# A change to a kernel

A Trainium2 kernel in raw Bass. Each change is traced through the code before it is run; then its result is given, and at the end why.

## The inputs

From the reference program:

~~~python
D_MODEL = 1024
BATCH = 1
SEQ = 1024
DEPTH = 1
DEC_BATCH = 8
DEC_SEQ = 4
PAST_LEN = 1024
PAGE_SIZE = 128
A_HEAD_DIM = 64
A_WIDTH = D_MODEL // 2
A_HEADS = A_WIDTH // A_HEAD_DIM
A_GROUPS = 2
A_HPG = A_HEADS // A_GROUPS
A_STATE = 64
A_CONV = 4
A_CONV_DIM = A_WIDTH + 2 * A_GROUPS * A_STATE
A_CHUNK = 128
B_CH = 16
B_WIDTH = D_MODEL // 2
B_GROUPS = B_WIDTH // B_CH
B_STATE = 64
C_HEAD_DIM = 64
C_WIDTH = D_MODEL // 2
C_HEADS = C_WIDTH // C_HEAD_DIM
C_KV_HEADS = 2
C_GQA = C_HEADS // C_KV_HEADS
C_KV_WIDTH = C_KV_HEADS * C_HEAD_DIM
WINDOW = 128
REL_BUCKETS = 32
REL_MAX_DIST = 128
D_FF = -(-8 * D_MODEL // (3 * 256)) * 256
N_BRANCH = 3
EPS = 1e-6
OFF_Z = 0
OFF_XBC = OFF_Z + A_WIDTH
OFF_DT = OFF_XBC + A_CONV_DIM
OFF_U = OFF_DT + A_HEADS
OFF_Q = OFF_U + B_WIDTH
OFF_K = OFF_Q + C_WIDTH
OFF_V = OFF_K + C_KV_WIDTH
OFF_GATE = OFF_V + C_KV_WIDTH
IN_COLS = OFF_GATE + N_BRANCH * D_MODEL
kernel_name = 'hybrid_ssd_s5_swa_step'
~~~

The reference program's inputs, by name, type and shape:

~~~text
x_prompt: float32 [1, 1024, 1024]
x_sample: float32 [8, 4, 1024]
state_ssd: float32 [1, 8, 8, 64, 64]
state_conv: float32 [1, 8, 3, 768]
state_s5_re: float32 [1, 8, 32, 64]
state_s5_im: float32 [1, 8, 32, 64]
cache_k: float32 [1, 8, 128, 2, 64]
cache_v: float32 [1, 8, 128, 2, 64]
norm1_w: float32 [1, 1024]
w_in: float32 [1, 1024, 5640]
conv_w: float32 [1, 4, 768]
conv_b: float32 [1, 768]
ssd_a_log: float32 [1, 8]
ssd_dt_bias: float32 [1, 8]
ssd_d: float32 [1, 8]
ssd_norm_w: float32 [1, 512]
s5_lam_re: float32 [1, 32, 64]
s5_lam_im: float32 [1, 32, 64]
s5_log_dt: float32 [1, 32]
s5_b_re: float32 [1, 32, 64, 16]
s5_b_im: float32 [1, 32, 64, 16]
s5_c_re: float32 [1, 32, 16, 64]
s5_c_im: float32 [1, 32, 16, 64]
s5_d: float32 [1, 32, 16]
s5_w_glu: float32 [1, 512, 1024]
attn_sinks: float32 [1, 8]
w_br_a: float32 [1, 512, 1024]
w_br_b: float32 [1, 512, 1024]
w_br_c: float32 [1, 512, 1024]
w_out: float32 [1, 1024, 1024]
norm2_w: float32 [1, 1024]
w_ffn_up: float32 [1, 1024, 5632]
w_ffn_down: float32 [1, 2816, 1024]
rel_bias: float32 [32, 8]
final_norm_w: float32 [1024]
~~~

## The kernel

This version passes the check below. Parts that the changes do not touch are left out, as marked.

~~~python
from collections import namedtuple
from contextlib import ExitStack
import math
import numpy as np
import concourse.bass as bass
from concourse import mybir
F32 = mybir.dt.float32
F32R = mybir.dt.float32r
BF16 = mybir.dt.bfloat16
ACT = mybir.ActivationFunctionType
ALU = mybir.AluOpType
AX = mybir.AxisListType
P = 128
D = 1024
SEQ = 1024
NSEQ, DSEQ = 8, 4
SMP = NSEQ * DSEQ
T = SEQ + SMP
KD = D // P
# ... lines 20 to 23 left out
HD = 64
DFF = 2816
# ... lines 26 to 47 left out
def used_columns(u):
    for p, nf in enumerate(FFN_PASSES):
# ... lines 50 to 52 left out
HALF = T // 2
CHUNK = HALF // 2
UP_PAIRS = DFF // P - 1
DOWN_TILES = [4, 6, 6, 6]
PAIRS = UP_PAIRS + 4 * len(DOWN_TILES)
# ... lines 58 to 63 stand in the diff
def order_of(x):
    return LAST_ORDER if x == PAIRS - 1 else ORDER
def done_count(x, product):
    return 7 * x + order_of(x).index(product) + 1
def depth(x):
    return 4 if x < UP_PAIRS else DOWN_TILES[(x - UP_PAIRS) // 4] // 2
# ... lines 70 to 117 left out
def build(nc, io):
# ... lines 119 to 123 left out
    SC = UO + CH
    top = ExitStack()
    ps_all = top.enter_context(nc.psum_tensor("ps", [P, 8, 512], F32))
    acc = [ps_all[:, n, :] for n in range(3)]
    bank = [ps_all[:, n, :] for n in range(8)]
    def sb(stack, name, shape, dt=F32):
        return stack.enter_context(nc.sbuf_tensor(name, shape, dt))
    def sem(name):
        return top.enter_context(nc.semaphore(name))
    HH = sb(top, "HH", [P, KD, T], F32R)
    HL = sb(top, "HL", [P, KD, T], F32R)
    WRAW = sb(top, "WRAW", [P, 2, 1024])
    WH = sb(top, "WH", [P, 2, 1024], F32R)
    WL = sb(top, "WL", [P, 2, 1024], F32R)
    GT = sb(top, "GT", [P, T])
# ... lines 139 to 145 left out
    def prm(name, a=0, n=None):
        at, width = PCOL[name]
        return PRM[:, at + a:at + (width if n is None else a + n)]
    IDENT = prm("ident")
# ... lines 150 to 204 left out
    DTT = sb(pdt, "DTT", [P, 10, 9, 8])
# ... lines 206 to 214 left out
    pd = ExitStack()
# ... lines 216 to 258 left out
    p2.close()
    p5 = ExitStack()
    SOP = sb(p5, "SOP", [P, 12, T], F32R)
    X1 = sb(p5, "X1", [P, KD, T])
    SQ5 = sb(p5, "SQ5", [P, T])
# ... lines 264 to 270 stand in the diff
    sb(p5, "padSTG", [P, 11 * T + 2 * T])
    STG = sb(p5, "STG", [P, STAGE, T], F32R)
    SAB = sb(p5, "SAB", [P, 2, HALF])
    FODD = sb(p5, "FODD", [P, T])
    RB = sb(p5, "RB", [P, 4, HALF])
    p5.close()
    p5 = ExitStack()
    sb(p5, "padFS", [P, 20 * T])
    FS = sb(p5, "FS", [P, 3, 384])
    p5.close()
    def dma_sem(name):
        return sem("dma_" + name)
    Count = namedtuple("Count", "sem base")
    def after(eng, count, value):
        eng.wait_ge(count.sem, count.base + value)
    et_half, vn_half = sem("exp_acum_half"), sem("v_new_half")
    conv_last, yn_ok = sem("conv_last_tap"), sem("y_a_normed")
# ... lines 288 to 294 stand in the diff
    SFN = {}
    def SF(name):
        return SP_[:, SFN.setdefault(name, len(SFN)), :]
    def conv_finish(dve, stt, i):
        dve.wait_ge(th_ok, i + 1)
        stt(PX[:, i, :], TH[:, i % 2, :], 1.0, CV[:, i % 2, :], ALU.add, ALU.mult).then_inc(xbc_ok, 1)
    def softplus_and_cumsum(dve, do, sync, tt, ts, stt):
# ... lines 302 to 305 left out
        do(tt(f(0)[:, 0:8, :], bank[3][:, 0:64].rearrange("p (a b) -> p a b", b=8),
              bc(prm("dt_bias").unsqueeze(1), [P, 8, 8]), ALU.add))
# ... lines 308 to 334 left out
        tt(f(6), f(5), bc(DTT[:, 9, 0, :].unsqueeze(1), [P, 9, 8]), ALU.mult).then_inc(ap_ok, 1)
# ... lines 336 to 338 left out
    pn_root, pn_rc, pn_rs = sem("norm_chunk_root_done"), sem("norm_chunk_rstd"), sem("norm_chunk_rstd_spread")
# ... lines 340 to 362 left out
    s_out = dma_sem("outputs")
# ... lines 364 to 388 left out
    s_x1s, s_x1c = Count(s_hot, 32), [Count(s_par, 16), Count(s_bc, 32), Count(s_ust, 64)]
    s_x1l = [Count(s_ks, 16), Count(s_vc, 16), Count(s_kt, 16)]
    s_wr = [Count(s, 16) for s in s_rawx]
    s_fst, s_fsl = [Count(s_xc[0], 64), Count(s_xc[1], 64), Count(s_xc[2], 128), Count(s_scv, 16)], Count(s_x[7], 32)
    s_fop = [Count(s_x[k], 32) for k in range(7)]
    wt_ok, wh_ok, wl_ok = Count(den_ok, 1), Count(us_ok, 1), Count(ar_ok, 1)
    pd, ar_used, dr = Count(bias_mm, 2), Count(step_ok, 1), Count(sem("quadrant_made"), 0)
    dd, si_ok = Count(den_inv, 1), Count(mag_ok, 1)
# ... lines 397 to 402 stand in the diff
    chain, row_tile = sem("dve_chain"), sem("row_tile_done")
    cn_sq, cn_add = sem("late_square_done"), sem("late_square_added")
    cn_used = sem("chunk_rstd_used")
    uscr = nc.dram_tensor("u_scratch", (512, T), F32, kind="Internal").ap()
# ... lines 407 to 417 left out
    def bc(a, shape):
        return a.broadcast_to(shape)
    def x1_wait(stage):
        def wait(eng, k):
            for n in range(3):
                eng.wait_ge(acc_free[n], TILE0[stage] + k + 1)
        return wait
    NORMS = [
        dict(src=lambda k: X0[:, k, :], hf=HF, weight="norm1"),
        None,
        dict(tiles=6, width=D, src=lambda k: X1[:, k, :], source_ready=x1_wait("out"), sq=[SQ5, GT], acc=AC5,
# ... lines 429 to 434 left out
    def norm_squares_act(q, beside=None):
        m = NORMS[q]
        for k in range(m["tiles"]):
# ... lines 438 to 441 left out
            nc.scalar.activation(m["sq"][k % 2][:], m["src"](k), ACT.Square).then_inc(sq_done, 1)
# ... lines 443 to 446 left out
    def y_square_act(j):
        nc.scalar.wait_ge(ya_ok, j + 1)
        nc.scalar.activation(PX[:, 8:12, y_cols(j)], PX[:, 0:4, y_cols(j)], ACT.Square).then_inc(pq_done, 1)
# ... lines 450 to 461 left out
    def y_roots_act():
        for n in range(3):
            mean = y_spread_at(n)[:, 0:CHUNKS[n][1]]
            nc.scalar.wait_ge(rs_sq, n + 1)
            nc.scalar.activation(mean, mean, ACT.Ln, bias=prm("eps")).then_inc(log_ok, 1)
        for n in range(3):
            mean = y_spread_at(n)[:, 0:CHUNKS[n][1]]
            nc.scalar.wait_ge(log_ok, n + 1)
            nc.scalar.activation(mean, mean, ACT.Exp, scale=-0.5).then_inc(rs_all, 1)
# ... lines 471 to 504 left out
    def x_first_square(eng, k):
        eng.wait_ge(x_loaded(0, k), 16)
        if k % 2 == 0:
            nc.scalar.activation(x_square_at(0, k), X0[:, k, 0:384], ACT.Square).then_inc(pq_done, 1)
# ... lines 509 to 533 left out
                last = nc.tensor.matmul(x_sums_at(0)[:, j:j + 1], x_square_at(0, k)[:, P * j:P * j + P], prm("ones", 0, 1),
                                        start=(k == 1 and j == 0), stop=k == KD - 1, skip_group_check=True)
# ... lines 536 to 543 left out
    def x_root_act(n):
        nc.scalar.wait_ge(pn_sum, n + 1)
        parts = [(P, 3 * n, 3 * n + 3)] if n < 2 else [(P, 6, 8), (SMP, 8, 9)]
        for rows, a, b in parts:
            nc.scalar.activation(RC[0:rows, a:b], x_sums_at(n)[0:rows, a - 3 * n:b - 3 * n], ACT.Sqrt,
                                 bias=prm("eps")[0:rows], scale=1.0 / D).then_inc(pn_root, 1)
# ... lines 550 to 553 left out
        for rows, a, b in parts:
# ... lines 555 to 582 left out
    def x_split_act(i0, i1):
        for i in range(i0, i1):
# ... lines 585 to 587 left out
            nc.scalar.copy(HH[:, k, c0:c0 + w], x_full(i)[:, 0:w]).then_inc(h_hi, 1)
# ... lines 589 to 594 left out
    def chunk_squares_act(q, n):
        m = NORMS[q]
        c0, w = CHUNKS[n]
        t0 = TILE0[m["stage"]]
        for k in LATE:
            nc.scalar.wait_ge(acc_free[n], t0 + k + 1)
            if n == 0:
                nc.scalar.wait_ge(sq_used, SQ_BASE[q] + k - 1)
            nc.scalar.activation(m["sq"][k % 2][:, c0:c0 + w], X1[:, k, c0:c0 + w], ACT.Square).then_inc(cn_sq, 1)
    def chunk_root_act(q, n):
        nc.scalar.wait_ge(pn_sum, 3 * (q - 1) + n + 1)
        parts = [(P, 3 * n, 3 * n + 3)] if n < 2 else [(P, 6, 8), (SMP, 8, 9)]
        for rows, a, b in parts:
            nc.scalar.activation(RC[0:rows, a:b], chunk_sums_at(n, q)[0:rows, a - 3 * n:b - 3 * n], ACT.Sqrt,
                                 bias=prm("eps")[0:rows], scale=1.0 / D).then_inc(pn_root, 1)
    def chunk_add_dve(q, n):
        m, dve = NORMS[q], nc.vector
        c0, w = CHUNKS[n]
        t0 = TILE0[m["stage"]]
        for k in LATE:
            dve.wait_ge(acc_done[n], t0 + k + 1)
# ... lines 616 to 626 left out
    def chunk_recip_dve(q, n):
# ... lines 628 to 630 left out
        for rows, a, b in parts:
            dve.reciprocal(RC[0:rows, a:b], RC[0:rows, a:b]).then_inc(pn_rc, 1)
# ... lines 633 to 639 left out
    def chunk_spread_pe(q, n):
# ... lines 641 to 647 left out
        last.then_inc(pn_rs, 1)
    def pool_low(q, i):
        return q == 2 and i % 3 == 1
    def low_wait(eng, q, i):
        by_pool = sum(pool_low(q, x) for x in range(i + 1))
        eng.wait_ge(h_lo, HF_BASE[q] + i + 1 - by_pool)
        if by_pool:
            eng.wait_ge(h_lo_pool, by_pool)
# ... lines 656 to 664 left out
    def norm_split_dve(q, i0=0, i1=3 * KD):
        m, dve = NORMS[q], nc.vector
        for i in range(i0, i1):
            n, k = divmod(i, KD)
            c0, w = CHUNKS[n]
            dve.wait_ge(pn_rs, 3 + n + 1)
# ... lines 671 to 681 left out
    def norm_split_act(q, beside=None, i0=0, i1=3 * KD):
        m, b = NORMS[q], HF_BASE[q]
        for i in range(i0, i1):
# ... lines 685 to 687 left out
            nc.scalar.copy(HH[:, k, c0:c0 + w], m["src"](k)[:, c0:c0 + w]).then_inc(h_hi, 1)
            if beside is not None:
                beside(i)
    def y_dst(j):
        return PU[:, j, :] if j < 4 else PX[:, j - 4, :]
    ATTN_STEPS = [*range(NBLK), None, *range(NBLK, 2 * NBLK)]
# ... lines 694 to 705 stand in the diff
        if u == FFN:
            flat = RINGB[:].rearrange("p a b -> p (a b)")
            return flat[:, 0:1024], flat[:, 1024:2048]
        if u == FFN + 1:
            return SOP[:, 10, 0:1024], SOP[:, 11, 0:1024]
# ... lines 711 to 713 left out
    def ring(g):
        n = depth(g // 7) * P
        s = g % RING
        both = (WH[:, s, :] if s < 2 else WL[:, s - 2, :] if s < 4 else
                RINGB[:, 2 * s - 8:2 * s - 6, :].rearrange("p a b -> p (a b)"))
        return both[:, 0:n], both[:, 512:512 + n]
# ... lines 720 to 733 left out
    def quad(product):
        return ps_all[:, QUAD[product]:QUAD[product] + 2, 0:CHUNK]
    def by_chunk(a):
        return a.rearrange("p (c w) -> p c w", c=2)
# ... lines 738 to 747 left out
    LOWER, UPPER = slice(0, HALF), slice(HALF, T)
    def moving(x, product, k, c):
        cols = slice(CHUNK * c, CHUNK * c + CHUNK)
        if x >= UP_PAIRS:
            d = (x - UP_PAIRS) // 4
            t = f_tile(F_AT[d][ORDER.index(product)] + k)
            return t[:, LOWER][:, cols], t[:, UPPER][:, cols]
        if product in (5, 6, 7):
            return [a[:, k, cols] for a in s_rows(product - 5)]
        at, half = {1: (0, LOWER), 2: (4, LOWER), 4: (4, UPPER), 3: (0, UPPER)}[product]
        return HH[:, at + k, half][:, cols], HL[:, at + k, half][:, cols]
# ... lines 759 to 772 left out
    def down_quadrant(m, t, n):
        return X1[:, 2 * m + n, (LOWER, UPPER)[t]]
    block = top.enter_context(nc.Block())
    @block.sync
    def _(sp):
        def first_weights(u):
            if u >= 4:
                sp.wait_ge(split_ok, u - 3 if u < 6 else u - 1)
            if u in (2, 3):
                sp.dma_start(WXR[:, u - 2, :], io["w"][u]).then_inc(s_rawx[u - 2], 16)
            else:
                sp.dma_start(WRAW[:, u % 2, :], io["w"][u]).then_inc(s_raw[u % 2], 16)
        def x_chunk(n, ks=range(KD)):
            c0, w = CHUNKS[n]
            for k in ks:
                sp.dma_start(X0[:, k, c0:c0 + w], io["x"][k][:, c0:c0 + w]).then_inc(x_loaded(n, k), 16)
# ... lines 789 to 796 left out
        sp.dma_start(BC[:], io["bc"]).then_inc(s_bc, 16)
        sp.dma_start(S0[:], io["s0"]).then_inc(s_bc, 16)
# ... lines 799 to 878 left out
        sp.wait_ge(s_out, 16 * 8)
        sp.dma_start(KS[:, :, 0:P], io["ks"]).then_inc(s_ks, 16)
        sp.dma_start(VC[:], io["vc"]).then_inc(s_vc, 16)
        weights_of(UNIT0["branch"] + 2, FFN + 2)
        def raw_load(x):
# ... lines 884 to 886 left out
            if x < UP_PAIRS:
# ... lines 888 to 890 left out
                sp.dma_start(dst[:], io["w"][u:u + 2].rearrange("a p n -> p a n")).then_inc(s.sem, 16)
# ... lines 892 to 894 left out
            while left:
# ... lines 896 to 899 left out
                sp.dma_start(dst[:, :, at * P:(at + n) * P],
                             io["w"][u:u + 2].rearrange("a p n -> p a n")[:, :, (f - f0) * P:(f - f0 + n) * P]).then_inc(s.sem, 16)
# ... lines 902 to 904 left out
        for k in range(LATE[0]):
            for n in range(3):
                sp.wait_ge(acc_free[n], TILE0["out"] + k + 1)
            sp.dma_start(xscr[k], X1[:, k, :]).then_inc(s_x1s.sem, 16)
        for n, (c0, w) in enumerate(CHUNKS):
            sp.wait_ge(acc_free[n], TILE0["out"] + KD)
            sp.dma_start(xscr[LATE[0]:KD].rearrange("k p t -> p k t")[:, :, c0:c0 + w],
                         X1[:, LATE[0]:KD, c0:c0 + w]).then_inc(s_x1c[n].sem, 16)
# ... lines 913 to 918 left out
        def x1_load(j):
            sp.dma_start(X1[:, j, :], xscr[j]).then_inc(s_x1l[(0, 1, 1, 2)[j // 2]].sem, 16)
# ... lines 921 to 950 left out
        for x in range(UP_PAIRS, PAIRS):
# ... lines 952 to 973 left out
            if (d, m) == (0, 2):
                after(sp, s_fsl, 16 * 7)
                for i in range(4):
                    f_load(1, i, done_count(UP_PAIRS, ORDER[i]))
# ... lines 978 to 984 left out
                f_load(2, 6, done_count(x, ORDER[4]))
            if (d, m) == (2, 0):
                for i in range(2):
                    f_load(3, i, done_count(x, ORDER[i]))
# ... lines 989 to 1000 stand in the diff
        nc.gpsimd.memset(ZERO[:], 0.0).then_inc(consts_ok, 1)
        pool.wait_ge(consts_ok, 1)
        def split(u, slot, loaded, tiles_done, wd):
            if tiles_done is not None:
                pool.wait_ge(acc_done[2], tiles_done)
            src = io["w"][u] if isinstance(u, int) else io["w"][bass.ds(u, 1)].rearrange("a p n -> (a p) n")
# ... lines 1007 to 1011 left out
        def split_packed(u):
            columns = lambda w: w.rearrange("p (k c) -> p k c", c=P)
            raw, wh = columns(WRAW[:, u % 2, :]), columns(WH[:, u % 2, :])
            pool.wait_ge(acc_done[2], TILE_END[u - 2])
            nc.gpsimd.dma_start(wh[:, :, 0:8], columns(io["w"][u])[:, :, 0:8]).then_inc(s_high[u % 2], 16)
# ... lines 1017 to 1026 left out
        def tt(out, a, b, op=ALU.mult):
            return nc.gpsimd.tensor_tensor(out, a, b, op)
# ... lines 1029 to 1165 left out
        def split_apart(u):
            wh, wl = high_low(u)
# ... lines 1168 to 1181 left out
            nc.gpsimd.tensor_tensor(wl, raw, wh.bitcast(F32), ALU.subtract).then_inc(split_ok, 1)
# ... lines 1183 to 1207 left out
        while u < FFN + 2:
# ... lines 1209 to 1228 left out
            if u == 6:
# ... lines 1230 to 1239 left out
                tt(PICK[:], PICK[:], prm("ident", 96, 8), ALU.add).then_inc(consts_ok, 1)
                nc.gpsimd.tensor_copy(IDB[:], IDENT).then_inc(consts_ok, 1)
                nc.gpsimd.tensor_copy(MASKB[:], prm("mask")).then_inc(consts_ok, 1)
                nc.gpsimd.tensor_copy(MASKSB[:], prm("mask_s")[0:SMP, :]).then_inc(consts_ok, 1)
# ... lines 1244 to 1266 left out
        def low(x, i):
            g, (a, n) = 7 * x + i, WEIGHT_AT[order_of(x)[i]]
            after(pool, wh_ok, g + 1)
            high, lo = ring(g)
            tt(in_tiles(lo), raw_part(x, a, n), in_tiles(high).bitcast(F32), ALU.subtract).then_inc(wl_ok.sem, 1)
        def difference(x, a, b, out, lows, sums):
            after(pool, wl_ok, 7 * x + lows)
            if 4 * x + sums > 0:
                after(pool, wt_ok, 4 * x + sums)
            tt(raw_part(x, *out), raw_part(x, *a), raw_part(x, *b), ALU.subtract).then_inc(wt_ok.sem, 1)
        norm_lows(0, KD)
        for x in range(PAIRS):
# ... lines 1279 to 1281 left out
            difference(x, W22, W12, W12, 1, 1)
            low(x, 1)
            low(x, 2)
            difference(x, W22, W11, W11, 2, 2)
            low(x, 3)
# ... lines 1287 to 1296 stand in the diff
            if apart is None:
                wh, wl = WH[:, slot, k * P:(k + 1) * P], WL[:, slot, k * P:(k + 1) * P]
            else:
                wh, wl = (a[:, k * P:(k + 1) * P] for a in high_low(apart))
            nc.tensor.matmul(out, wh, rl, start=start, stop=False)
            nc.tensor.matmul(out, wl, rh, start=False, stop=False)
            return nc.tensor.matmul(out, wh, rh, start=False, stop=stop)
# ... lines 1304 to 1312 left out
        def tile(no, slot, koff, nk, RH, RL, kbase=0, before=None, chunks=range(3), before_no=None):
# ... lines 1314 to 1331 left out
        def simple_loop(name, pairs, nk, RH, RL, skip=0, kbase=0, before=None):
            u0, t0 = UNIT0[name] + skip, TILE0[name] + skip
# ... lines 1334 to 1336 left out
        def first_unit(name, before, pairs=4, nk=KD, RH=HH, RL=HL):
# ... lines 1338 to 1341 left out
        def last_pair(name, q, nk=KD, RH=HH, RL=HL):
# ... lines 1343 to 1569 left out
        def ssd_chunk(n):
            smp = n == NBLK
            rows = SMP if smp else P
            cols = (lambda a: a[:, SEQ:T]) if smp else (lambda a: blk(a, n))
# ... lines 1574 to 1602 left out
            for g in range(2):
                mask = MASKSB[:] if smp else MASKB[:]
                last = nc.tensor.matmul(bank[5 + g][0:rows, 0:4 * rows], IDB[0:rows, 0:rows],
                                        bc(mask.unsqueeze(1), [rows, 4, rows]), start=False, stop=True,
                                        skip_group_check=True)
# ... lines 1608 to 1626 left out
            for p in range(2):
# ... lines 1628 to 1630 left out
                for h in sorted(heads):
                    m = L[0:rows, h, 0:rows] if not smp else LS[:, 1, h, :]
                    nc.tensor.matmul(y_at(h), XS[0:rows, h * HD:(h + 1) * HD], m, start=p == 0 or smp, stop=smp,
                                     skip_group_check=True)
# ... lines 1635 to 1662 left out
        def scores(p):
# ... lines 1664 to 1679 left out
            lo = P if n == 0 else 0
# ... lines 1681 to 1746 left out
        def pv(p):
# ... lines 1748 to 1751 left out
            if a is None:
# ... lines 1753 to 1759 left out
                for b, kv in pairs:
                    last = nc.tensor.matmul(out(b, kv), VN[:, b * P + 64 * kv:b * P + 64 * kv + 64],
                                            PT[0:DSEQ, 1, at(b, kv):at(b, kv) + 16], start=False, stop=True,
                                            skip_group_check=True)
# ... lines 1764 to 1790 left out
        def bank_free(x, product):
            if x == 0:
                for n, tiles in {1: ((0, 1), (1, 1)), 5: ((2, 1), (0, 2)), 7: ((1, 2), (2, 2))}.get(product, ()):
                    pe.wait_ge(acc_free[n], FFN_TILE + tiles)
                if product == 6:
                    after(pe, ar_used, 1)
                if product == 3:
                    after(pe, dr, 1)
                if product == 4:
                    after(pe, dr, 2)
                if product in (5, 6, 7, 3):
                    after(pe, sl_ok, 4 * {5: 1, 6: 2, 7: 3, 3: 4}[product])
            elif x < UP_PAIRS:
                after(pe, *{1: (ar_used, 2 * x), 6: (ar_used, 2 * x + 1), 5: (dr, 5 * x - 1), 3: (dr, 5 * x + 1),
                             7: (dr, 5 * x), 4: (dr, 5 * x + 2), 2: (dr, 5 * x - 2)}[product])
            else:
                y = 9 * (x - UP_PAIRS)
                if y == 0 and product in (1, 5, 7, 2):
                    after(pe, *{1: (ar_used, 2 * x), 5: (dr, 5 * x - 1), 7: (dr, 5 * x), 2: (dr, 5 * x - 2)}[product])
                else:
                    turn = {1: y - 3, 6: y + 1, 5: y - 1, 3: y + 2, 7: y, 4: y + 3, 2: y - 2}[product]
                    after(pe, dd, turn)
# ... lines 1813 to 1851 stand in the diff
        def out_dma(dst, src):
            act.dma_start(dst, src).then_inc(s_out, 16)
            outs[0] += 1
        def outs_landed():
            act.wait_ge(s_out, 16 * outs[0])
        def evict(no, dst):
            for n, (c0, w) in enumerate(CHUNKS):
                act.wait_ge(acc_done[n], no + 1)
                nc.scalar.copy(dst[:, c0:c0 + w], acc[n][0:dst.shape[0], 0:w]).then_inc(acc_free[n], 1)
# ... lines 1861 to 1863 left out
        def gate(g, chunks=range(3)):
# ... lines 1865 to 1867 left out
            for n in chunks:
                c0, w = CHUNKS[n]
                act.wait_ge(acc_done[n], no + 1)
                nc.scalar.activation(GT[:, c0:c0 + w], acc_of(no, n)[:, 0:w], ACT.Tanh, scale=0.5).then_inc(acc_free[n], 1)
            if 2 in chunks:
                evicted(no)
                act.dma_start(tscr[g], GT[:]).then_inc(s_gst, 16)
        act.dma_start(PRM[:], io["params"]).then_inc(s_par, 16)
        act.dma_start(HOT[:], io["hot"]).then_inc(s_hot, 16)
        act.dma_start(RTAB[:], io["rtab"]).then_inc(s_hot, 16)
# ... lines 1878 to 1880 left out
        nc.scalar.activation(SF("step"), prm("log_dt"), ACT.Exp).then_inc(step_ok, 1)
        act.wait_ge(ar_ok, 1)
        nc.scalar.activation(SF("mag"), SF("ar"), ACT.Exp).then_inc(mag_ok, 1)
        def high_weights(u):
            if u in (2, 3):
                act.wait_ge(s_rawx[u - 2], 16)
                nc.scalar.copy(high_low(u)[0], WXR[:, u - 2, :]).then_inc(first_high, 1)
# ... lines 1888 to 1890 left out
            nc.scalar.copy(high_low(u)[0], WRAW[:, u % 2, :]).then_inc(first_high, 1)
        def high_halves():
            for half in range(2):
                c = slice(512 * half, 512 * half + 512)
                for u in range(2):
                    act.wait_ge(s_raw[u], 16)
                    nc.scalar.copy(WH[:, u, c], WRAW[:, u, c]).then_inc(first_high, 1)
        def bias_rows(half):
            r = 64 * half
            act.wait_ge(bias_mm, half + 1)
            nc.scalar.copy(BT8[r:r + 8, :], bank[2 + half][r:r + 8, 0:BHALF]).then_inc(bias_ev, 1)
# ... lines 1902 to 1937 left out
        def u_sample_copy():
            act.wait_ge(s_uld, 12 * 16)
            nc.scalar.copy(U[P // 2:P, :, 0:UO], U[0:P // 2, :, UO + CH + 1:UC]).then_inc(us_ok, 1)
# ... lines 1941 to 2095 left out
        for n in range(NBLK + 1):
# ... lines 2097 to 2115 left out
            for h in range(8):
                dst = LS[:, 0, h, :] if smp else L[:, h, :]
                last = nc.scalar.activation(dst, bank[5 + h // 4][0:rows, (h % 4) * rows:(h % 4 + 1) * rows], ACT.Exp,
                                            bias=DTT[0:rows, 7, n, h:h + 1])
# ... lines 2120 to 2231 left out
        def x_again(k):
            act.dma_start(X1[:, k, :], io["x"][k]).then_inc(s_x[k], 16)
# ... lines 2234 to 2259 left out
        def weight_high(g):
# ... lines 2261 to 2266 left out
            product = order_of(x)[i]
            if product in (5, 6, 7, 4):
                after(act, wt_ok, 4 * x + {5: 1, 7: 2, 6: 3, 4: 4}[product])
            nc.scalar.copy(in_tiles(ring(g)[0]), raw_part(x, *WEIGHT_AT[product])).then_inc(wh_ok.sem, 1)
# ... lines 2271 to 2274 left out
        def h_sum_high(s):
            if s == 3:
                act.wait_ge(acc_done[2], FFN_TILE + 2)
            for k in range(4):
                after(act, ss_ok, 4 * (0, 2, 1, 3)[s] + k + 1)
                nc.scalar.copy(s_dest(s)[0][:, k, :], s_source(s)[:, k, :]).then_inc(sh_ok.sem, 1)
        def f_high(q, i):
# ... lines 2282 to 2290 left out
            nc.scalar.copy(f_stage(q, i)[0], f_source(i)).then_inc(fh_ok.sem, 1)
# ... lines 2292 to 2304 left out
        for x in range(UP_PAIRS):
# ... lines 2306 to 2314 left out
            nc.scalar.copy(by_chunk(R1), quad(1)).then_inc(ar_used.sem, 1)
# ... lines 2316 to 2327 left out
            nc.scalar.copy(by_chunk(R2), quad(6)).then_inc(ar_used.sem, 1)
# ... lines 2329 to 2333 left out
                f_high(q, 5)
            weight_high(g + 9)
            silu(x, RG, 3)
            if q is not None:
# ... lines 2338 to 2346 stand in the diff
            for i in range(7):
                if 7 * x + i + AHEAD < 7 * PAIRS:
                    weight_high(7 * x + i + AHEAD)
                if i in (2, 4):
                    for e in beside[0:2] if i == 2 else beside[2:]:
                        f_high(10, e)
                if m >= 1 and i == 1:
                    if m >= 2:
# ... lines 2355 to 2386 stand in the diff
        def do(ins):
            ins.then_inc(chain, 1)
            count[0] += 1
        def sync():
            dve.wait_ge(chain, count[0])
        def tt(out, a, b, op=ALU.mult):
            return nc.vector.tensor_tensor(out, a, b, op)
# ... lines 2394 to 2397 left out
        def stt(out, a, s, b, op0=ALU.mult, op1=ALU.mult):
            return nc.vector.scalar_tensor_tensor(out=out, in0=a, scalar=s, in1=b, op0=op0, op1=op1)
# ... lines 2400 to 2420 left out
        nc.vector.reciprocal(SF("den"), SF("den")).then_inc(den_inv, 1)
# ... lines 2422 to 2476 left out
        for b in range(4):
            pr0 = 4 * b
            dve.wait_ge(st_mm, b + 1)
            sums = [ps_all[:, 3:5, 0:3 * SC].rearrange("p i (a c) -> p i a c", a=3),
# ... lines 2481 to 2794 left out
        def add_to_x1(stage, norm=None):
            for k in range(KD if norm is None else LATE[0]):
# ... lines 2797 to 2799 left out
                for n, (c0, w) in enumerate(CHUNKS):
                    dve.wait_ge(acc_done[n], no + 1)
                    tt(X1[:, k, c0:c0 + w], X1[:, k, c0:c0 + w], acc[n][:, 0:w], ALU.add).then_inc(acc_free[n], 1)
# ... lines 2803 to 2820 left out
        def first_product(n):
# ... lines 2822 to 2824 left out
            tt(GT[:, c0:c0 + w], FS[:, n, 0:w], bank[3 + n][:, 0:w]).then_inc(acc_free[n], 1)
# ... lines 2826 to 2831 left out
        def h_sum_low(s):
            if s == 2:
                dve.wait_ge(acc_done[2], FFN_TILE + 2)
            high, lo = s_dest(s)
            for k in range(4):
                after(dve, sh_ok, 4 * s + k + 1)
                tt(lo[:, k, :], s_source(s)[:, k, :], high[:, k, :].bitcast(F32), ALU.subtract).then_inc(sl_ok.sem, 1)
# ... lines 2839 to 2849 left out
        def quadrant(x, out, held, product, turn):
            after(dve, pd, done_count(x, product))
            tt(by_chunk(out), by_chunk(held), quad(product), ALU.add).then_inc(dr.sem, 1)
# ... lines 2853 to 2859 left out
        def f_low(q, i):
            e = 7 * q + i
            after(dve, fh_ok, e + 1)
            high, lo, _ = f_stage(q, i)
            tt(lo, f_source(i), high.bitcast(F32), ALU.subtract).then_inc(fl_ok.sem, 1)
# ... lines 2865 to 2874 left out
        for x in range(UP_PAIRS):
# ... lines 2876 to 2899 left out
            quadrant(x, f[:, LOWER], R2, 3, 3)
            after(dve, dr, 5 * x + 4)
            ffn_product(x, LOWER, RG, 1)
# ... lines 2903 to 2906 left out
            ffn_product(x, UPPER, RV, 2)
        def down_add(x, m, t, n, product, turn=0):
            y = 9 * (x - UP_PAIRS)
            after(dve, pd, done_count(x, product))
            if turn:
# ... lines 2912 to 2932 stand in the diff
            down_add(x, m, 1, 1, 5)
            down_add(x, m, 1, 1, 7, 2)
            down_add(x, m, 0, 1, 6)
            down_add(x, m, 1, 0, 6)
            down_add(x, m, 1, 1, 6, 3)
            if x == UP_PAIRS:
                f_sums(10)
            if x == UP_PAIRS + 1:
                f_low(10, 2)
                f_sum_last(10)
                f_low(10, 3)
# ... lines 2944 to 2955 stand in the diff
                f_low(10, 1)
            down_add(x, m, 0, 1, 3, 4)
            if x == UP_PAIRS + 1:
# ... lines 2959 to 2978 stand in the diff
    import concourse.bacc as _bacc
    from concourse.bass_utils import run_bass_kernel_spmd as _run
    a = {k: _np.asarray(v) for k, v in inputs.items()}
    f32 = _np.float32
    def cols(x):
# ... lines 2984 to 2986 left out
    x = cols({"p": a["x_prompt"][0], "s": a["x_sample"]}).reshape(KD, P, T)
    w_in = a["w_in"][0]
    z0, xbc0, dt0, u0, q0, k0, v0, g0 = 0, 512, 1280, 1288, 1800, 2312, 2440, 2568
# ... lines 2990 to 3060 left out
    ks = a["cache_k"][0].reshape(NSEQ, P, P).transpose(2, 0, 1)
# ... lines 3062 to 3064 left out
    outs = {"y": (KD, P, T), "ssd_p": (P, 4, HD), "conv_p": (P, 6, 3), "conv_s": (P, 6, 24), "s5p": (P, 2, 16),
# ... lines 3066 to 3068 left out
    io, arrays = {}, {}
    for name, v in ins.items():
        arrays["in_" + name] = _np.ascontiguousarray(v, dtype=f32)
        io[name] = nc.dram_tensor("in_" + name, v.shape, F32, kind="ExternalInput").ap()
    for name, shape in outs.items():
        io[name] = nc.dram_tensor("out_" + name, shape, F32, kind="ExternalOutput").ap()
# ... lines 3075 to 3093 left out
~~~

## The check

Each version is built for the chip and then run in the instruction-level simulator with its race detector on. The run must end, and the outputs must be finite and agree with the reference within bounds. A version can fail by a data race, a semaphore race, a deadlock, NaN or inf, wrong values, a read of memory that it has not written, or a refusal by the build. The simulator fills memory that was never written with NaN and refuses most reads of bytes that still belong to an earlier tile.

## Change 1, to the kernel above

~~~diff
--- before.py
+++ after.py
@@ -58,6 +58,8 @@
 ORDER, LAST_ORDER = (1, 5, 7, 6, 2, 3, 4), (1, 5, 7, 6, 4, 3, 2)
 QUAD = {1: 0, 6: 0, 5: 2, 3: 2, 7: 4, 4: 4, 2: 6}
 FRESH = (1, 5, 7, 2)
+LAST_CHUNK = (5, 7, 6, 4, 3, 2)
+TOKENS = 88
 RING = 6
 AHEAD = 4
 STAGE = 4
@@ -264,7 +266,7 @@
     AC5 = sb(p5, "AC5", [P, T])
     RAWB = sb(p5, "RAWB", [P, 2, 1024])
     RINGB = sb(p5, "RINGB", [P, 4, 512], F32R)
-    RC2 = sb(p5, "RC2", [P, 2])
+    RC2 = sb(p5, "RC2", [P, 14])
     p5.close()
     p5 = ExitStack()
     SPREAD = sb(p5, "SPREAD", [P, T])
@@ -288,7 +290,7 @@
     den_ok, den_inv, up_ok, rows_ok = sem("s5_den"), sem("s5_den_inverse"), sem("s5_powers"), sem("s5_rows_ready")
     pool_chain = sem("pool_chain")
     bsscr = nc.dram_tensor("bias_s_scratch", (8, BW_S), F32, kind="Internal").ap()
-    N_OUT_TOTAL = 11 + 2 * KD
+    N_OUT_TOTAL = 11 + 12
     LF = L[0:SMP, :, :].rearrange("p a b -> p (a b)")
     LS = LF[:, 0:512].rearrange("p (i h q) -> p i h q", i=2, h=8)
     BTM = LF[:, 512:1024].rearrange("p (b d) -> p b d", b=4)
@@ -397,6 +399,7 @@
     ss_ok, sh_ok, sl_ok = Count(hf_done, 48), Count(h_hi, 48), Count(h_lo, 40)
     fm_ok, fs_ok, fh_ok, fl_ok = Count(sem("ffn_ready"), 0), Count(sem("ffn_sum"), 0), Count(sin_ok, 1), Count(w_ok, 1)
     fsq, fad, fsum, froot, frc = Count(sq_done, 6), Count(sq_used, 6), Count(pn_sum, 6), Count(pn_root, 8), Count(pn_rc, 8)
+    fspr = Count(pn_rs, 6)
     y_ok, yp_ok, sc_ok = sem("y_final"), sem("y_final_by_pool"), sem("spread_copied")
     h_lo_pool = sem("h_low_by_pool")
     log_ok, rs_all = sem("ssd_log_done"), sem("ssd_rstd_spread")
@@ -694,12 +697,30 @@
     NSTEP = len(ATTN_STEPS)
     def branch_at(p):
         return p - 1 if p >= 1 else None
-    BY_POOL = (0, 1)
-    def row_done(eng, i, k):
-        if k in BY_POOL:
-            eng.wait_ge(yp_ok, 2 * i + k + 1)
+    BY_POOL = (0, 1, 2)
+    LAST = PAIRS - 1
+    GROUPS = 4
+    def group_cols(g):
+        t0 = (HALF, 0)[g % 2] + CHUNK * (g // 2)
+        return slice(t0, t0 + CHUNK)
+    def group_bank(g):
+        return bank[QUAD[(1, 7)[g % 2]] + g // 2]
+    def group_sums(g):
+        return group_bank(g)[0:TOKENS, 496:499]
+    def group_roots(g):
+        return RC2[0:TOKENS, 3 * g:3 * g + 3]
+    def last_part(c, product):
+        return 7 * LAST + 1 + 6 * c + LAST_CHUNK.index(product) + 1
+    def last_add(c, n):
+        return 9 * (LAST - UP_PAIRS) + 1 + 8 * c + n
+    OUT_ROWS = [(0, 3), (3, 6), (6, 8)]
+    def rows_done(eng, g, k0, k1):
+        if k1 <= len(BY_POOL):
+            eng.wait_ge(yp_ok, 3 * g + k1)
         else:
-            eng.wait_ge(y_ok, 6 * i + k - 1)
+            eng.wait_ge(y_ok, 5 * g + k1 - 3)
+    def group_out(g, k0, k1):
+        return io["y"][k0:k1, :, group_cols(g)].rearrange("k p t -> p k t"), X1[:, k0:k1, group_cols(g)]
     def acc_of(no, n):
         return bank[3 + n] if no in (TILE0["up0"] + 1, TILE0["out"] + 7) else acc[n]
     def high_low(u):
@@ -989,12 +1010,11 @@
             if (d, m) == (2, 3):
                 f_load(3, 5, done_count(x, ORDER[3]))
                 f_load(3, 6, done_count(x, ORDER[4]))
-        for k in (2, 0, 3, 4, 1, 5, 6, 7):
-            row_done(sp, 0, k)
-            sp.dma_start(io["y"][k][:, UPPER], X1[:, k, UPPER]).then_inc(s_out, 16)
-        for k in (2, 4, 0, 6):
-            row_done(sp, 1, k)
-            sp.dma_start(io["y"][k][:, LOWER], X1[:, k, LOWER]).then_inc(s_out, 16)
+        for g in range(GROUPS):
+            for rows in OUT_ROWS:
+                if (g, rows) != (GROUPS - 1, OUT_ROWS[0]):
+                    rows_done(sp, g, *rows)
+                    sp.dma_start(*group_out(g, *rows)).then_inc(s_out, 16)
         sp.wait_ge(s_out, 16 * N_OUT_TOTAL)
     @block.gpsimd
     def _(pool):
@@ -1287,10 +1307,11 @@
             difference(x, W21, W11, W11, 4, 3)
             for i in range(4, 7):
                 low(x, i)
-        for i, half in enumerate((UPPER, LOWER)):
-            pool.wait_ge(sc_ok, i + 1)
+        for g in range(GROUPS):
+            pool.wait_ge(sc_ok, g + 1)
             for k in BY_POOL:
-                tt(X1[:, k, half], X1[:, k, half], SPREAD[:, half]).then_inc(yp_ok, 1)
+                row = X1[:, k, group_cols(g)]
+                tt(row, row, SPREAD[:, group_cols(g)]).then_inc(yp_ok, 1)
     @block.tensor
     def _(pe):
         def mm3(out, k, slot, rh, rl, start, stop, apart=None):
@@ -1813,39 +1834,64 @@
                 if (x - UP_PAIRS) % 4 == 0:
                     d = (x - UP_PAIRS) // 4
                     after(pe, s_fop[ORDER.index(product)], 8 * sum(DOWN_TILES[:d + 1]))
+        def product_chunk(x, i, c):
+            product, nk = order_of(x)[i], depth(x)
+            high, lo = ring(7 * x + i)
+            out = quad(product)[:, c, :]
+            for k in range(nk):
+                mh, ml = moving(x, product, k, c)
+                wh, wl = high[:, k * P:(k + 1) * P], lo[:, k * P:(k + 1) * P]
+                nc.tensor.matmul(out, wh, ml, start=product in FRESH and k == 0, stop=False, skip_group_check=True)
+                nc.tensor.matmul(out, wl, mh, start=False, stop=False, skip_group_check=True)
+                last = nc.tensor.matmul(out, wh, mh, start=False, stop=k == nk - 1, skip_group_check=True)
+            return last
         def strassen_product(x, i):
-            product, nk, g = order_of(x)[i], depth(x), 7 * x + i
-            bank_free(x, product)
-            after(pe, wl_ok, g + 1)
-            high, lo = ring(g)
-            for c in range(2):
-                out = quad(product)[:, c, :]
-                for k in range(nk):
-                    mh, ml = moving(x, product, k, c)
-                    wh, wl = high[:, k * P:(k + 1) * P], lo[:, k * P:(k + 1) * P]
-                    nc.tensor.matmul(out, wh, ml, start=product in FRESH and k == 0, stop=False, skip_group_check=True)
-                    nc.tensor.matmul(out, wl, mh, start=False, stop=False, skip_group_check=True)
-                    last = nc.tensor.matmul(out, wh, mh, start=False, stop=k == nk - 1, skip_group_check=True)
-            last.then_inc(pd.sem, 1)
-        for x in range(PAIRS - 1):
+            bank_free(x, order_of(x)[i])
+            after(pe, wl_ok, 7 * x + i + 1)
+            product_chunk(x, i, 0)
+            product_chunk(x, i, 1).then_inc(pd.sem, 1)
+        def last_product(c, product):
+            i = order_of(LAST).index(product)
+            if c == 0 and product in (5, 7, 2):
+                bank_free(LAST, product)
+            if c == 0 and product == 6:
+                after(pe, dd, last_add(0, 0))
+            if product in (4, 3):
+                after(pe, dd, last_add(c, {4: 2, 3: 1}[product]))
+            if c == 0:
+                after(pe, wl_ok, 7 * LAST + i + 1)
+            product_chunk(LAST, i, c).then_inc(pd.sem, 1)
+        def final_sums(g):
+            after(pe, fad, 7 + 2 * g)
+            t0 = group_cols(g).start
+            for b in range(3):
+                last = nc.tensor.matmul(group_sums(g)[:, b:b + 1], AC5[:, t0 + TOKENS * b:t0 + TOKENS * (b + 1)], prm("ones", 0, 1),
+                                        start=True, stop=True, skip_group_check=True)
+            last.then_inc(fsum.sem, 1)
+        def final_spread(g):
+            after(pe, frc, g + 1)
+            for b in range(3):
+                last = nc.tensor.matmul(group_bank(g)[:, TOKENS * b:TOKENS * (b + 1)], bc(group_roots(g)[:, b:b + 1], [TOKENS, P]),
+                                        IDENT[0:TOKENS, 0:TOKENS], start=True, stop=True, skip_group_check=True)
+            last.then_inc(fspr.sem, 1)
+        for x in range(LAST):
             for i in range(7):
                 strassen_product(x, i)
-        def final_sum(product, half, squares, start, stop):
-            for c in range(2):
-                last = nc.tensor.matmul(quad(product)[:, c, :], prm("ones"), by_chunk(squares[:, half])[:, c, :], start=start,
-                                        stop=stop, skip_group_check=True)
-            return last
-        for i in range(6):
-            strassen_product(PAIRS - 1, i)
-        after(pe, dd, 9 * (PAIRS - UP_PAIRS - 1) + 5)
-        after(pe, fad, 7)
-        final_sum(1, UPPER, AC5, True, True).then_inc(fsum.sem, 1)
-        strassen_product(PAIRS - 1, 6)
-        after(pe, dd, 9 * (PAIRS - UP_PAIRS - 1) + 7)
-        after(pe, fad, 8)
-        final_sum(7, LOWER, AC5, True, False)
-        after(pe, fsq, 10)
-        final_sum(7, LOWER, SQ5, False, True).then_inc(fsum.sem, 1)
+        strassen_product(LAST, 0)
+        for product in LAST_CHUNK:
+            last_product(0, product)
+        final_sums(0)
+        last_product(1, 5)
+        final_spread(0)
+        final_sums(1)
+        last_product(1, 7)
+        final_spread(1)
+        for product in LAST_CHUNK[2:]:
+            last_product(1, product)
+        final_sums(2)
+        final_spread(2)
+        final_sums(3)
+        final_spread(3)
     @block.scalar
     def _(act):
         outs = [0]
@@ -2338,9 +2384,9 @@
                 f_high(q, 6)
             weight_high(g + 10)
         silu(UP_PAIRS - 1, RV, 5)
-        def final_square(k, half, out, adds):
+        def final_square(k, cols, out, adds):
             after(act, dd, adds)
-            nc.scalar.activation(out[:, half], X1[:, k, half], ACT.Square).then_inc(fsq.sem, 1)
+            nc.scalar.activation(out[:, cols], X1[:, k, cols], ACT.Square).then_inc(fsq.sem, 1)
         for x in range(UP_PAIRS, PAIRS):
             beside = {UP_PAIRS: (0, 1), UP_PAIRS + 1: (2, 3, 4, 5, 6)}.get(x, ())
             y, m = 9 * (x - UP_PAIRS), x - (PAIRS - 4)
@@ -2355,32 +2401,36 @@
                         after(act, fad, (1, 3)[m - 2])
                     final_square(2 * m - 2, slice(0, T), SQ5, y)
                     final_square(2 * m - 1, slice(0, T), GT, y)
-                if m == 1 and i == 4:
-                    for k in BY_POOL:
+                if m in (1, 2) and i == 4:
+                    for k in ((0, 1), (2,))[m - 1]:
                         nc.scalar.mul(X1[:, k, :], X1[:, k, :], prm("normf", k, 1))
                 if m == 3 and i == 4:
                     nc.scalar.activation(RC2[:, 0:1], ZERO[:], ACT.Sqrt)
-        y = 9 * (PAIRS - UP_PAIRS - 1)
+        def final_root(g):
+            after(act, fsum, g + 1)
+            nc.scalar.activation(group_roots(g), group_sums(g), ACT.Sqrt, bias=prm("eps")[0:TOKENS], scale=1.0 / D).then_inc(froot.sem, 1)
+        def spread_copy(g):
+            after(act, fspr, g + 1)
+            nc.scalar.copy(SPREAD[:, group_cols(g)], group_bank(g)[:, 0:CHUNK]).then_inc(sc_ok, 1)
         after(act, fad, 5)
-        final_square(7, UPPER, GT, y + 6)
-        final_square(6, UPPER, SQ5, y + 7)
-        def final_root(i):
-            after(act, fsum, i + 1)
-            sums = quad((1, 7)[i])
-            nc.scalar.activation(sums, sums, ACT.Sqrt, bias=prm("eps"), scale=1.0 / D).then_inc(froot.sem, 1)
-        def spread_copy(i):
-            after(act, frc, i + 1)
-            nc.scalar.copy(by_chunk(SPREAD[:, (UPPER, LOWER)[i]]), quad((1, 7)[i])).then_inc(sc_ok, 1)
-        final_square(7, LOWER, GT, y + 8)
-        final_root(0)
-        spread_copy(0)
-        final_square(6, LOWER, SQ5, y + 9)
-        final_root(1)
-        spread_copy(1)
-        for k in (3, 1, 5, 7):
-            row_done(act, 1, k)
-            out_dma(io["y"][k][:, LOWER], X1[:, k, LOWER])
-        assert outs[0] + KD + KD // 2 == N_OUT_TOTAL
+        for c in range(2):
+            u, l = group_cols(2 * c), group_cols(2 * c + 1)
+            final_square(7, u, GT, last_add(c, 3))
+            final_square(6, u, SQ5, last_add(c, 6))
+            final_square(7, l, GT, last_add(c, 7))
+            if c == 1:
+                spread_copy(1)
+            final_square(6, l, SQ5, last_add(c, 8))
+            final_root(2 * c)
+            if c == 0:
+                spread_copy(0)
+                final_root(1)
+        spread_copy(2)
+        final_root(3)
+        spread_copy(3)
+        rows_done(act, GROUPS - 1, *OUT_ROWS[0])
+        out_dma(*group_out(GROUPS - 1, *OUT_ROWS[0]))
+        assert outs[0] + 11 == N_OUT_TOTAL
     @block.vector
     def _(dve):
         count = [0]
@@ -2912,21 +2962,32 @@
                 after(dve, dd, y + turn)
             a = by_chunk(down_quadrant(m, t, n))
             tt(a, a, quad(product), ALU.add).then_inc(dd.sem, 1)
-        def square_sum(half, squares, turn):
+        def square_sum(cols, squares, turn):
             after(dve, fsq, turn)
-            tt(AC5[:, half], AC5[:, half], squares[:, half], ALU.add).then_inc(fad.sem, 1)
-        def final_recip(i):
-            after(dve, froot, i + 1)
-            sums = quad((1, 7)[i])
-            dve.reciprocal(sums, sums).then_inc(frc.sem, 1)
-        def final_rows(i, ks):
-            dve.wait_ge(sc_ok, i + 1)
-            half = (UPPER, LOWER)[i]
+            tt(AC5[:, cols], AC5[:, cols], squares[:, cols], ALU.add).then_inc(fad.sem, 1)
+        def last_down_add(c, product, t, n, turn=0):
+            after(dve, pd, last_part(c, product))
+            if turn:
+                after(dve, dd, last_add(c, turn))
+            a = down_quadrant(3, t, n)[:, CHUNK * c:CHUNK * c + CHUNK]
+            tt(a, a, quad(product)[:, c, :], ALU.add).then_inc(dd.sem, 1)
+        def group_square_sum(g, k):
+            n = 6 + 2 * g + (k == 6)
+            if k == 6:
+                after(dve, fad, n - 1)
+            square_sum(group_cols(g), (SQ5, GT)[k - 6], n + 1)
+        def final_recip(g):
+            after(dve, froot, g + 1)
+            dve.reciprocal(group_roots(g), group_roots(g)).then_inc(frc.sem, 1)
+        def final_rows(g, ks):
+            dve.wait_ge(sc_ok, g + 1)
             for k in ks:
-                row = by_chunk(X1[:, k, half])
-                stt(row, row, prm("normf", k, 1), quad((1, 7)[i]), ALU.mult, ALU.mult).then_inc(y_ok, 1)
+                row = X1[:, k, group_cols(g)]
+                stt(row, row, prm("normf", k, 1), group_bank(g)[:, 0:CHUNK], ALU.mult, ALU.mult).then_inc(y_ok, 1)
         for x in range(UP_PAIRS, PAIRS):
             d, m = divmod(x - UP_PAIRS, 4)
+            if x == LAST:
+                break
             if d == 0:
                 after(dve, s_x1l[(0, 1, 1, 2)[m]], (32, 64, 64, 32)[m])
             down_add(x, m, 0, 0, 1)
@@ -2944,12 +3005,10 @@
             if d == 3 and m == 1:
                 after(dve, fsq, 2)
                 tt(AC5[:], SQ5[:], GT[:], ALU.add).then_inc(fad.sem, 1)
-            if d == 3 and m >= 2:
+            if d == 3 and m == 2:
                 for j in range(2):
-                    after(dve, fad, 2 * m - 3 + j)
-                    square_sum(slice(0, T), (SQ5, GT)[j], 2 * m - 1 + j)
-            if x == PAIRS - 1:
-                break
+                    after(dve, fad, 1 + j)
+                    square_sum(slice(0, T), (SQ5, GT)[j], 3 + j)
             down_add(x, m, 0, 0, 2, 1)
             if x == UP_PAIRS:
                 f_low(10, 0)
@@ -2959,20 +3018,50 @@
                 for i in range(4, 7):
                     f_low(10, i)
             down_add(x, m, 1, 0, 4, 5)
+        down_add(LAST, 3, 0, 0, 1)
+        after(dve, fad, 3)
+        square_sum(slice(0, T), SQ5, 5)
+        last_down_add(0, 5, 1, 1)
+        after(dve, fad, 4)
+        square_sum(slice(0, T), GT, 6)
+        last_down_add(0, 7, 1, 1, 1)
+        last_down_add(0, 6, 1, 1, 2)
+        last_down_add(0, 6, 1, 0)
+        last_down_add(0, 6, 0, 1)
         after(dve, fad, 5)
-        square_sum(UPPER, GT, 7)
-        down_add(x, m, 1, 0, 4, 5)
-        after(dve, fad, 6)
-        square_sum(UPPER, SQ5, 8)
-        down_add(x, m, 0, 1, 3, 4)
-        square_sum(LOWER, GT, 9)
+        group_square_sum(0, 7)
+        last_down_add(0, 4, 1, 0, 4)
+        last_down_add(0, 3, 0, 1, 5)
+        group_square_sum(0, 6)
+        last_down_add(0, 2, 0, 0, 0)
+        group_square_sum(1, 7)
+        group_square_sum(1, 6)
         final_recip(0)
-        final_rows(0, (2,))
-        down_add(x, m, 0, 0, 2, 1)
-        final_rows(0, (3, 4, 5, 6))
+        last_down_add(1, 5, 1, 1)
+        final_rows(0, (3, 4))
         final_recip(1)
-        final_rows(0, (7,))
-        final_rows(1, range(2, KD))
+        final_rows(0, (5,))
+        last_down_add(1, 7, 1, 1, 1)
+        final_rows(0, (6, 7))
+        final_rows(1, (3, 4))
+        last_down_add(1, 6, 1, 1, 2)
+        last_down_add(1, 6, 1, 0)
+        last_down_add(1, 6, 0, 1)
+        group_square_sum(2, 7)
+        last_down_add(1, 4, 1, 0, 4)
+        final_rows(1, (5,))
+        group_square_sum(2, 6)
+        last_down_add(1, 3, 0, 1, 5)
+        final_rows(1, (6,))
+        group_square_sum(3, 7)
+        last_down_add(1, 2, 0, 0)
+        final_rows(1, (7,))
+        group_square_sum(3, 6)
+        final_recip(2)
+        final_rows(2, (3, 4))
+        final_recip(3)
+        final_rows(2, (5, 6, 7))
+        final_rows(3, range(3, KD))
     top.close()
 def kernel(**inputs):
     import numpy as _np
~~~

### Trace

**Step 1. The hunks in order.**
- Constants: `LAST_CHUNK`, `TOKENS = 88`.
- `RC2` grows from 2 to 14 floats. `N_OUT_TOTAL` becomes 11 + 12.
- `fspr = Count(pn_rs, 6)` is new.
- `BY_POOL` gains row 2. Four column groups get `group_cols`, `group_bank`, `group_sums`, `group_roots`, `last_part`, `last_add` and `rows_done`.
- SP: eleven output DMAs by group.
- Pool: three rows per group, counted on `yp_ok`.
- PE: the last pair runs product 1 whole, then six products per chunk, with `final_sums` and `final_spread` between them.
- ACT: squares by group, then roots and spread copies.
- DVE: adds by chunk, group square sums, reciprocals, rows.

**Step 2. Geometry.** T = 1056, HALF = 528, CHUNK = 264 = 3·88. UP_PAIRS = 21, PAIRS = 37, LAST = 36. Groups 0 to 3 cover columns 528:792, 0:264, 792:1056 and 264:528. `group_bank` gives banks 0, 4, 1, 5. The sums sit at columns 496:499, clear of 0:264, and inside the 512-float bank.

**Step 3. Do the `pd` counts agree?** 36 full pairs give 252, and product 1 gives 253. `last_part(0, 5)` = 252+1+0+0+1 = 254 and `last_part(1, 2)` = 252+1+6+5+1 = 265. PE issues 5,7,6,4,3,2 twice, each with one `then_inc(pd.sem, 1)`. They agree.

**Step 4. Do the `dd` counts agree?** The base is 9·15 = 135, and the product 1 add makes 136, which is `last_add(0, 0)`. Chunk 0 adds in DVE order: 5 (137), 7 (138), 6 three times (139, 140, 141), 4 (142), 3 (143), 2 (144). Chunk 1: 5 (145), 7 (146), 6 (147, 148, 149), 4 (150), 3 (151), 2 (152). `last_add(1, 3)` = 136+8+3 = 147, the first of the chunk 1 product 6 adds. The turn-less add of product 2 reads row 6 lower, written by the product 1 add; the earlier wait for `last_add(0, 5)` already covers 136.

**Step 5. PE bank reuse.** Product 6 chunk 0 waits for 136, so the read of banks 0 and 1 is over. Products 4 and 3 wait for `last_add(c, 2)` and `last_add(c, 1)`. `final_sums(0)` clears written bits in bank 0 only, while product 6 chunk 1 accumulates in bank 1, so its bits stand. `final_sums(1)` uses bank 4 and chunk 1 of product 7 uses bank 5. DVE reads of these banks precede the `fad` increments 7 and 9 that the sums await. No collision here.

**Step 6. Could `SPREAD` overwrite moving tiles still in use?** `SPREAD` lies over the first T floats of `SOP`. The `F_AT` table is left out. If tile 0 is in use, `moving` for chunk 1 reads 264:528 and 792:1056 of it. The copies of groups 0 and 1 write 528:792 and 0:264, and groups 2 and 3 follow all products. The columns are disjoint on either reading.

**Step 7. Operands.** Sums: lhsT `AC5` [128, 88], rhs ones [128, 1], out [88, 1]. Spread: lhsT roots broadcast [88, 128], rhs `IDENT[0:88, 0:88]`, out [128, 88] in columns 88b. Token order matches. Highest RC2 index: 3·3+3 = 12 < 14. The SBUF growth is 48 bytes, and the total cannot be formed from the shown lines.

**Step 8. Squares.** ACT gives `fsq` 1 to 6 on full rows, then 7 to 10 for chunk 0 and 11 to 14 for chunk 1. `group_square_sum(g, k)` waits for 7+2g and 8+2g and makes `fad` 6+2g and 7+2g. `final_sums(g)` waits for 7+2g. These match.

**Step 9. Walk of the interleaving, chunk 0.** ACT squares against 139, 142, 143, 144, then `final_root(0)` on `fsum` 1. PE reaches `final_sums(0)` after chunk 0, on `fad` 7. DVE goes on to `fad` 9 and `final_recip(0)`. PE runs product 5 chunk 1, then `final_spread(0)` gives `fspr` 1. ACT does `spread_copy(0)`, making `sc_ok` = 1, then `final_root(1)` on `fsum` 2. DVE adds product 5 (145), does rows (3, 4) of group 0, and `final_recip(1)`. PE passes product 7 chunk 1 (pd 261) and `final_spread(1)`, making `fspr` 2. Everything advances so far.

**Step 10. Walk, chunk 1: who raises `sc_ok` to 2?** ACT at c = 1 begins with

`final_square(7, u, GT, last_add(c, 3))`

which waits for `dd` 147. Next come squares awaiting 150 and 151, and only then

`if c == 1: spread_copy(1)`.

DVE meanwhile runs

`last_down_add(1, 7, 1, 1, 1)` (dd 146), `final_rows(0, (6, 7))`, `final_rows(1, (3, 4))`, `last_down_add(1, 6, 1, 1, 2)`.

`final_rows(1, ...)` starts with `dve.wait_ge(sc_ok, g + 1)`, that is `sc_ok` ≥ 2. The add that makes 147 stands behind it on the same engine.

**Step 11. Could another instruction break the circle?** `sc_ok` is incremented in `spread_copy` alone among the printed lines, once per copy, and ACT has issued one. Each increment of `dd` in the tail is a DVE add. Value 147 comes from the add behind the `sc_ok` wait. ACT cannot pass its wait, since its instructions are in order, and neither can DVE. PE keeps going: products 6, 4, 3, 2, and 4 needs only 146 while 3 needs 145; then `final_sums(2)` waits for `fad` 11, which needs DVE. Pool waits for `sc_ok` 2 as well. SP waits for `y_ok` of group 1. No engine can supply either value.

**Step 12. The remaining places, briefly.** Row 2 is squared at m = 2, i = 1 and scaled at i = 4, in ACT order, so the square uses the unscaled row. `rows_done` for (3, 6) asks 5g+3 on `y_ok`, and for (0, 3) asks 3g+3 on `yp_ok`; DVE makes five increments per group and Pool three. Output DMAs: 11 on SP, one on ACT, 12 in all, matching the total.

**Step 13. Weighing.** The counts, banks and operands hold. One fault is certain on every schedule: ACT holds at `dd` 147 ahead of `spread_copy(1)`, while DVE holds at `sc_ok` 2 ahead of the add that makes 147. No earlier fault was found in the printed lines. The forecast is a hang in the last pair.

Verdict before the run: it deadlocks (chance of passing: 3 in 100).

### Result

The version deadlocked.

~~~text
DeadlockException: Deadlock detected!
simulate(): machine quiescent with 60 timeline(s) still parked — deadlock:
  core 0 I-14401: parked on SemWait { wait: SyncWait { sync_type: semaphore, id: 145, ant_name: Some("square_added"), wait_mode: sem_ge_imm, wait_value: Some(17), wait_reg: None }, receive_overhead_ns: 29 }
  core 0 I-17276: parked on SemWait { wait: SyncWait { sync_type: semaphore, id: 105, ant_name: Some("s5_den_inverse"), wait_mode: sem_ge_imm, wait_value: Some(148), wait_reg: None }, receive_overhead_ns: 8 }
[cut]
~~~

## Trying a fix

Steps 10 and 11 found it. `s5_den_inverse` 148 is `dd` 147 plus its base of 1, the first ACT wait at c = 1. `square_added` 17 is `fad` 11 plus 6, PE's wait in `final_sums(2)`. The message is cut. ACT must run `spread_copy(1)` before that square.

~~~diff
--- before.py
+++ after.py
@@ -2419,6 +2419,4 @@
             final_square(6, u, SQ5, last_add(c, 6))
             final_square(7, l, GT, last_add(c, 7))
-            if c == 1:
-                spread_copy(1)
             final_square(6, l, SQ5, last_add(c, 8))
             final_root(2 * c)
@@ -2426,4 +2424,5 @@
                 spread_copy(0)
                 final_root(1)
+                spread_copy(1)
         spread_copy(2)
         final_root(3)
~~~

`spread_copy(1)` now needs only `fspr` 2, which rests on product 7 of chunk 1 and `final_recip(1)`. Neither needs a chunk 1 square, so `sc_ok` reaches 2 and DVE can make `dd` 147. All counts stay. The copy now may run beside chunk 1 products, yet it writes columns 0:264, which they likely do not read. A race hidden by the hang, in left-out tile placement or the reused `RC2` column, is the remaining risk. Chance of passing: 85 in 100.

The patched version passed the check.

The pass confirms that ACT, DVE and PE now finish the tail, with no second fault under this check; it was not run on a chip. The patch cures the fault. It adds no order and gives up no overlap, since the add for `dd` 147 already stood behind `sc_ok` 2. By `moving`, chunk 1 reads only columns 264:528 and 792:1056 of a tile, whichever tile `F_AT` names. That columns 0:264 are unread rests on the left-out `f_tile` giving tiles that lie as those of `SOP` do. Copies 2 and 3 need no such move.

## Why change 1 failed

The rule comes from the code: each engine takes its waits in its own program order, so what an engine must give for an add may not stand behind its own wait for that add.

Before the change, `final_rows(0, (2,))` stood ahead of the add for `y + 9` only, and ACT ran `spread_copy(0)` before its square that waits for `y + 9`.

A chip would hang too. The skill page on PSUM calls the ScalarE and VectorE queues strict FIFO, and "Debugging Trainium Hangs" lists unsatisfiable semaphore waits as a cause. Not run on a chip.

The trace in hindsight. The forecast was right. Steps 10 and 11 decided it.

Step 11 is false in "SP waits for `y_ok` of group 1": `OUT_ROWS` starts with (0, 3), so SP parks first on `yp_ok` 3·1 + 3 = 6, which Pool must supply.

Step 7 is false in "Highest RC2 index: 3·3+3 = 12": 12 is the slice end, and the highest index is 11.

Step 6 left `F_AT` open, and its columns are disjoint whichever tile is named, but it rests on the left-out `f_tile`. The deadlock does not settle that. The patched version keeps the same tiles and columns and passed with the race detector on. The trace named no second fault.

To carry over. When work is split into interleaved groups, list each engine's waits in program order and check that no increment that another engine must receive before an add stands behind a wait for that add. Here that increment was the one of `sc_ok` by `spread_copy(1)`.
